# A change to a kernel

A Trainium2 kernel in raw Bass. Each change is traced through the code before it is run; then its result is given, and at the end why.

## The inputs

From the reference program:

~~~python
D_MODEL = 1024
BATCH = 1
SEQ = 512
DEPTH = 1
GRID_W = 64
CTX_LEN = 256
CHUNK = 128
RET_HEADS = 4
RET_DK = 128
RET_DV = 128
ML_HEADS = 4
ML_DH = 128
RET_W = RET_HEADS * RET_DK
RET_VW = RET_HEADS * RET_DV
ML_W = ML_HEADS * ML_DH
N_ML_GATES = 4 * ML_HEADS
FFN_HIDDEN = -((-8 * D_MODEL) // (3 * 256)) * 256
ROPE_BASE = 10000.0
EPS = 1e-6
IN_WIDTHS = (RET_W, RET_W, RET_VW, RET_VW, ML_W, ML_W, ML_W, ML_W, N_ML_GATES, D_MODEL, D_MODEL)
IN_COLS = sum(IN_WIDTHS)
DEPTH_2 = 4
N_MIXERS = 3
N_A = (DEPTH_2 + 2) // 3
N_B = (DEPTH_2 + 1) // 3
N_C = DEPTH_2 // 3
NORM_EPS = 1e-6
Q_BLOCK = 128
NEG_INF = -1e30
MOD_GAIN = 0.5
A_HEADS = 8
A_Q_RANK = 512
A_KV_RANK = 256
A_NOPE = 128
A_ROPE = 64
A_VDIM = 128
A_WIDTH = A_HEADS * A_VDIM
A_IN = A_Q_RANK + A_KV_RANK + A_ROPE + A_WIDTH
B_HEADS = 16
B_KV_HEADS = 4
B_GROUP = B_HEADS // B_KV_HEADS
B_HDIM = 64
B_WINDOW = 128
B_BLOCK = 128
B_WIDTH = B_HEADS * B_HDIM
B_KVW = B_KV_HEADS * B_HDIM
C_WIDTH = D_MODEL
def setup_inputs(seed=0):
    out = dict(first_inputs(seed))
    for name, value in second_inputs(seed + 1).items():
        if name != "x":
            out[name + "_2"] = value
    return out
def setup_inputs(seed=0):
    import zlib
    import numpy as np
    out = dict(_drawn_inputs(seed))
    spreads = {}
    factors = {'norm1_gain': 5.105,
     'norm2_gain': 8.0,
     'g_pre_2': 7.23,
     'g_post_2': 8.0,
     'a_g_q_2': 8.0,
     'a_g_kv_2': 8.0,
     'b_sink_2': 8.0,
     'c_conv_b_2': 5.258,
     'c_f_freq_2': 8.0}
    for name, (base, spread) in spreads.items():
        noise = np.random.default_rng([zlib.crc32(name.encode()), seed]).standard_normal(out[name].shape)
        drawn = base * np.exp(spread * noise) if base else spread * noise
        out[name] = __import__('jax').numpy.asarray(drawn.astype(out[name].dtype))
    for name, factor in factors.items():
        out[name] = (out[name] * factor).astype(out[name].dtype)
    return out
~~~

## The kernel

This version passes the check below. Parts that the changes do not touch are left out, as marked.

~~~python
import math
from collections import deque
from contextlib import ExitStack
import numpy as np
import concourse.bass as bass
from concourse import mybir
F32 = mybir.dt.float32
F32R = mybir.dt.float32r
ALU = mybir.AluOpType
ACT = mybir.ActivationFunctionType
AX = mybir.AxisListType
P = 128
D = 1024
KD = 8
NC_, NX = 256, 512
T = NC_ + NX
SEGS = ((0, NC_), (NC_, T))
CSEG, XSEG = SEGS[:1], SEGS[1:]
# ... lines 19 to 32 left out
        self.sem, self.n, self.at, self.counted = sem, 0, {}, False
# ... lines 34 to 48 left out
        self.free = deque((i, None) for i in range(n))
    def take(self):
        return Place(*self.free.popleft())
    def claim(self, i):
        x = next(x for x in self.free if x[0] == i)
        self.free.remove(x)
        return Place(*x)
    def drop(self, *places):
        for x in places:
            self.free.append((x.i, x))
# ... lines 59 to 61 left out
    def wait_ge(self, sem, n):
        if n > self.top.get(sem.name, 0):
            self.top[sem.name] = n
            if self.engine is not None:
                self.engine.wait_ge(sem, n)
# ... lines 67 to 73 left out
    def __init__(self, nk, rhs, src, groups, off, tok=0):
        self.nk, self.rhs, self.src, self.groups, self.off, self.tok = nk, rhs, src, groups, off, tok
        self.banks, self.blocks, self.warm = [], {}, []
def build_program(nc, I, O):
    ctx = ExitStack()
    made = [0]
    def sb(shape, dt=F32, name="t", stack=None):
        made[0] += 1
        return (stack or ctx).enter_context(nc.sbuf_tensor(f"{name}_{made[0]}", shape, dt))
    def sem(name):
        return ctx.enter_context(nc.semaphore(name))
# ... lines 85 to 95 left out
    def emptied(place):
        return place.prev.by.of(place.prev) if place.prev and place.prev.by else (pe.sem, 0)
# ... lines 98 to 113 left out
    MODX = sb([P, 144], name="modx")
    MODC = sb([P, 144], name="modc")
    COEF = sb([P, 160], name="coef")
    TMP = sb([P, NT, T], name="tmp")
# ... lines 118 to 124 left out
    wall = I["wall"]
# ... lines 126 to 133 left out
    HH = sb([P, KD, T], F32R, "hh", sH)
    HL = sb([P, KD, T], F32R, "hl", sH)
    H = (HH, HL)
# ... lines 137 to 145 left out
    CS = sb([P, 2, NX], name="cs", stack=s2)
# ... lines 147 to 163 left out
    CS2 = sb([P, 2, NX], name="cs2", stack=sX)
# ... lines 165 to 175 left out
    QR = sb([P, 2, 2, T], F32R, "qr", sM)
    QN1 = [sb([P, T], F32R, "qn", sM) for _ in range(2)]
    KN = [sb([P, 2, T], F32R, "kn", sM) for _ in range(2)]
# ... lines 179 to 181 left out
    Q2 = sb([P, 2, 2, T], F32R, "q2", sS)
    KG = [sb([P, 2, T], F32R, "kg", sS) for _ in range(2)]
# ... lines 184 to 203 left out
    WSLOT = [(WH[:, i, :], WL[:, i, :]) for i in range(NS)] + [(XH[:, i, :], XL[:, i, :]) for i in range(NS)]
    QN = ((HH[:, 7, :], HL[:, 7, :]), (QN1[0][:, :], QN1[1][:, :]))
    CQP = (HH[:, 0:4, :], HL[:, 0:4, :])
    CKP = (HH[:, 4:6, :], HL[:, 4:6, :])
    KR = (HH[:, 6, :], HL[:, 6, :])
# ... lines 209 to 211 left out
        a, _ = CAT[name]
        return cols[p0:p1, a + i:a + i + n]
    s_raw, s_mod, s_early = dmas("raw", NR), dmas("mod", NM), dmas("early", NE)
    s_cc, s_cols, s_cb, s_cs, s_mask, s_wd = (dmas(x)[0] for x in ("cc", "cols", "cb", "cs", "mask", "wd"))
    s_x, s_tmp, s_ptmp = dmas("x", KD), dmas("tmp", NT), dmas("ptmp", NT)
    s_ctx, s_cs2, s_out, s_fw = (dmas(x)[0] for x in ("ctx", "cs2", "out", "fw"))
    s_park = dict(zip((0, NC_), dmas("park", 2)))
    s_up, s_u = dmas("upark", NT), dmas("u", 6)
    s_w3, s_del, s_tab, s_tc = dmas("w3", 2), dmas("del", 2), dmas("tab", 4), dmas("times")[0]
    order = []
    banks, tmps = Ring(8), Ring(NT)
# ... lines 223 to 234 stand in the diff
    def block(tile, k, width=1):
        m = wt["at"] // 8
        let_go(m)
        ahead(min(m + AHEAD, wt["cap"]))
        assert wt["made"] > m
        tile.blocks[k] = (m, (wt["at"] % 8) * P)
        wt["end"][m] = (tile, k)
        wt["at"] += width
# ... lines 243 to 273 left out
        for _ in range(n):
# ... lines 275 to 305 left out
    def spread(main, extra):
        n, at = len(main), 0
        for i, f in enumerate(main):
            f()
            to = (i + 1) * len(extra) // n
# ... lines 311 to 324 stand in the diff
                pump(pumps)
                evac(g)
        return [lambda k=k: step(k) for k in range(nk)]
    def wide_stages(n, nk, rhs, src, groups, evac, off=0, warm=()):
        gs = [Tile(nk, rhs, src, groups, off) for _ in range(n)]
        gs[0].warm = warm
# ... lines 331 to 342 left out
        def __init__(self, n, wide, nk, rhs, sx, sc, stay=True):
# ... lines 344 to 368 left out
    def play(stages):
        for f in stages:
            f()
    def chunks_of(a, b):
        return [(c0, min(b, c0 + 512)) for c0 in range(a, b, 512)]
    def rms_stages(rid, X, src, a, b, width, nk):
        cs = chunks_of(a, b)
        bk = [banks.take() for _ in cs]
# ... lines 377 to 381 left out
        R = tmps.take()
# ... lines 383 to 416 left out
    tH = norm_stages(0, [[(s_x[k], "x")] for k in range(KD)], SEGS, (COEF[:, 8:16], COEF[:, 0:8]),
                     (MODC[:, 0:8], MODX[:, 0:8]), (dve, "coef1"), 0, R0, (act, ("rstd", 0)), None)
    h0 = tH
    qr, kr, pp, vbuf = Ring(2), Ring(2), Ring(5), Ring(2)
    SW64 = ((0, 64, 64), (64, 0, 64))
    SW32 = ((0, 32, 32), (32, 0, 32), (64, 96, 32), (96, 64, 32))
    SC = float(P) ** -0.5
    got = {}
    def v_stages(ph, pair):
        def evac(g):
            v = vbuf.take()
            got["v", ph, pair] = v
            for i in range(3):
                stage("evict", g, g.banks[i], ps[:, g.banks[i].i, :], V1[:, v.i, 2 * i:2 * i + 2, :].rearrange("p a b -> p (a b)"),
                      1.0, ("v", ph, pair, i), v)
                banks.drop(g.banks[i])
# ... lines 433 to 447 stand in the diff
        stage("rope_plain", g, b, ps[:, b.i, :], scale, j, m, dst, name, place)
        banks.drop(b)
        tmps.drop(j, m)
    def kq_stages(ph, h, rot):
# ... lines 452 to 502 left out
        rs, bk = {}, {}
# ... lines 504 to 541 left out
    for _ in range(6):
# ... lines 543 to 564 left out
        bk = [banks.take() for _ in range(2)]
# ... lines 566 to 643 left out
    for _ in range(6):
# ... lines 645 to 652 left out
        for _ in range(2):
# ... lines 654 to 670 left out
        for _ in range(2):
# ... lines 672 to 696 left out
        play(tile_stages(KD, H, mH, XSEG, ev_out(c), off=NC_, warm=() if c else [(None, 9)]))
# ... lines 698 to 701 left out
    R = rms_stages(1, F, x1, NC_, T, D, KD)
    tH = norm_stages(1, x1, XSEG, (COEF[:, 0:8],), (MODX[:, 24:32],), (dve, "coef2"), NC_, R, (act, ("rstd", 1)), (pe, last_tile["x1"]))
# ... lines 704 to 727 left out
    R = rms_stages(2, F, xf, NC_, T, D, KD)
# ... lines 729 to 736 left out
    def layer_in(l, tx, hfree):
        c0, c = 48 + 24 * l, 32 + 32 * l
# ... lines 739 to 744 left out
        R = rms_stages(10 + l, F, tx, 0, T, D, KD)
# ... lines 746 to 771 left out
        src = out_begin(l, tO, att_end, XSEG)
# ... lines 773 to 776 left out
        bk, R = [banks.take()], tmps.take()
# ... lines 778 to 786 left out
    def cross(before, l, first, leave, n):
        tO, att_end = before
        q = l - 1
        c0, c = 48 + 24 * l, 32 + 32 * l
        need(f"sh{l}")
        need(f"sc{l}")
        src = out_begin(q, tO, att_end, SEGS)
# ... lines 794 to 811 left out
        R = tmps.take()
        def rest(i):
            for k in range(KD):
                last.context(i, k)
# ... lines 816 to 861 left out
        at = {0: (COEF[:, c + 8:c + 16], MODC[:, c0:c0 + 8], (pe, last.ctx_tiles[5])), NC_: (COEF[:, c:c + 8], MODX[:, c0:c0 + 8], (pe, last.main_tiles[5]))}
# ... lines 863 to 904 left out
    def normed(l):
        sx, sc = ([(dve, ("H", (10 + l, a), k)) for k in range(KD)] for a in (NC_, 0))
        return sx, sc, list(zip(sx, sc))
    def silu_evac(l, c):
        def evac(g):
            t = [tmps.take() for _ in g.groups]
            stage("silu", l, c, g, t)
            banks.drop(*g.banks)
            tmps.drop(*t)
# ... lines 914 to 924 stand in the diff
            t = tmps.take()
            stage("exp", u, s, u["bk"][s], u["sm"], t)
            banks.drop(*u["bk"][s])
            u["t"].append(t)
# ... lines 929 to 941 left out
        def multiply(self):
# ... lines 943 to 946 left out
            if c == 0 and u["i"] == 0:
                self.ob = 13 - self.ob if self.n else 7
                self.n += 1
                u["box"]["b"] = banks.claim(self.ob)
            stage("value", u, c, n, p)
            self.ptr.drop(p)
            if 2 * c + n == len(u["keys"]) and u["done"]:
                stage("take", u)
                banks.drop(u["box"]["b"])
# ... lines 956 to 963 stand in the diff
            self.multiply()
            if n:
# ... lines 966 to 970 left out
            if n > 2:
                self.transpose(b, 2)
# ... lines 973 to 991 stand in the diff
    def mla(l, j, enter, with_ctx, att_free):
        cq_free[l] = att_free
        gr = SEGS if with_ctx else XSEG
# ... lines 995 to 999 left out
        tH, done = enter(gr, cq)
        def latent_norm(base, nk, segs, width, gain):
            a, b = segs[0][0], segs[-1][1]
            src = [[(act, ("cq", l, base + k, x)) for x, _ in segs] for k in range(nk)]
            R = rms_stages(("lat", l, base), CQ[:, base:base + nk], src, a, b, width, nk)
# ... lines 1005 to 1036 left out
        tq = [(dve, ("half", l, k)) for k in range(4)]
        tk = [(dve, ("half", l, 4 + k)) for k in range(2)]
        wt["six"] = 0
        free = [(dve, ("half", l, 6)), *att_free, *[(pe, ("w", m)) for m in slot_of if slot_of[m][0] >= NS]]
        ptr = Ring(4)
        att = Attend(ptr)
        vb, qrb, qn, kn = Ring(2), Ring(2), Ring(2), Ring(2)
        b2 = {}
        def make_v(pair):
            def evac(g):
                v = vb.take()
                b2["v", pair] = v
                for i in range(3):
# ... lines 1050 to 1063 stand in the diff
                    p = ring.take()
                    b2[key, h] = p
                    for i, (a, b) in enumerate(g.groups):
                        stage("split", g, g.banks[i], ps[:, g.banks[i].i, 0:b - a], dst[0][:, a:b], dst[1][:, a:b], None, (key, l, h, a), p,
# ... lines 1068 to 1077 stand in the diff
                bx = {}
                for i in range(n):
                    end = i == n - 1 and (q0 == 0 or not with_ctx)
                    v, q = b2["v", h // 2], b2["qr", h // 2]
                    att.push({"l": l, "kind": "mla", "h": h, "qt": q0 + 2 * i, "qts": (q0 + 2 * i, q0 + 2 * i + 1), "k1": k1, "i": i,
                              "keys": list(range(k1 // P)), "box": bx, "done": i == n - 1, "q0": q0, "n": n, "pair": h // 2,
# ... lines 1084 to 1102 stand in the diff
        return tO, (dve, ("take", l, 7, 0 if with_ctx else 2))
    def two_in(before, l, evac):
        sx, sc, tH = normed(l)
        first = Two(6, 3, KD, H, sx, sc)
        cross(before, l, first, evac, 6)
# ... lines 1108 to 1121 left out
    def swa(l, before, att_free):
        tH = two_in(before, l, lambda c: silu_evac(l, c))
        for c in range(6, 8):
            play(tile_stages(KD, H, tH, SEGS, silu_evac(l, c)))
        ptr = Ring(4)
        att = Attend(ptr)
        free = [*att_free, *tail_weights[l]]
        kb, qb = Ring(2), Ring(2)
        b2 = {}
        def make_v():
            def evac(g):
                for i in range(3):
                    stage("v_twice", l, g, g.banks[i], i, free)
                    banks.drop(g.banks[i])
            play(tile_stages(KD, H, tH, None, evac, tok=6))
        def make_k(n):
            def evac(g):
                p = kb.take()
                b2["kg", n] = p
# ... lines 1141 to 1158 stand in the diff
                bx = {}
                for i in range(2):
                    qt = q0 + i
                    j = qt - 2
                    b0, b1 = max(0, j - 1), min(3, j + 1)
                    keys = [0, 1] + ([] if qt < 2 else list(range(2 + b0, 3 + b1)))
                    end = q0 == 0 and i == 1
                    att.push({"l": l, "kind": "swa", "h": tile, "qt": qt, "i": i, "keys": keys, "box": bx, "done": i == 1, "q0": q0, "n": 2,
                              "pair": 0, "v": V4[:, :, tile // 2 * P:tile // 2 * P + P], "q": Q2[:, q.i, :, :], "k": [KG[x][:, k.i, :] for x in range(2)],
                              "scale": 0.125, "f0": 256, "w": P * len(keys),
# ... lines 1169 to 1174 stand in the diff
        make_k(0)
# ... lines 1176 to 1185 stand in the diff
        return tO, (dve, ("take", l, 7, 0))
    SEG = {1: (NC_, NX), 0: (0, NC_)}
    TAB = {1: HHf[:, 0:4096], 0: HHf[:, 4096:5120]}
# ... lines 1189 to 1196 left out
    def table(name, seg, g, k, c0, c1):
        n = SEG[seg][1]
        h = n // 2
        nk, width, base = (h // P, n, 0) if name == "fwd" else (n // P, h, 2 * (h // P) * n)
        at = base + (g * nk + k) * width
        return TAB[seg][:, at + c0:at + c1]
    def hyena(l, before, att_free):
# ... lines 1204 to 1235 left out
        tH = two_in(before, l, conv)
# ... lines 1237 to 1241 left out
        for base in range(6, 24, 6):
# ... lines 1243 to 1254 left out
        def spectra(m, following):
            seg = 1 - m // 4
            n = SEG[seg][1]
            nt = n // P
# ... lines 1259 to 1299 left out
        def convolve(m):
            seg, q = 1 - m // 4, m % 4
            a, n = SEG[seg]
            nt, h = n // P, n // 2
# ... lines 1304 to 1367 left out
        for _ in range(4):
# ... lines 1369 to 1396 left out
        tH = layer_in(0, tX, (pe, last_tile["ffn", 1]))
        play(wide_stages(3, KD, H, tH, gr, cq, warm=[(None, 22)]))
        return tH, None
    before = mla(0, 0, enter_0, True, start_free)
    before = swa(1, before, tail(0))
    before = hyena(2, before, tail(1))
# ... lines 1403 to 1406 left out
    before = mla(3, 1, enter_3, False, tail(2))
# ... lines 1408 to 1412 left out
    def wait_all(w, *marks):
        for m in marks:
            if m is None:
                continue
            if isinstance(m, Place):
                w.wait_ge(*emptied(m))
            elif isinstance(m, tuple) and isinstance(m[0], Signal):
                w.wait_ge(*m[0].of(m[1]))
            else:
                wait_all(w, *m)
# ... lines 1423 to 1426 left out
    def tensor_program(e, w):
# ... lines 1428 to 1431 left out
        def warm(place, *paced):
            w.wait_ge(*act.of("zeror"))
            w.wait_ge(*emptied(place))
            for mark, n in paced:
                wait_all(w, mark)
                for _ in range(n):
                    e.matmul(ps[:, place.i, :], zeror[:, :], onesr[:, 0:1].broadcast_to([P, 512]), start=True, stop=True)
# ... lines 1439 to 1458 left out
        def weights_at(g, k, width=1):
# ... lines 1460 to 1464 left out
            hi, lo = WSLOT[slot_of[m][0]]
# ... lines 1466 to 1470 left out
        def product(g, k):
# ... lines 1472 to 1475 left out
            for (a, b), p in zip(g.groups, g.banks):
                if k == 0:
                    w.wait_ge(*emptied(p))
                R = (g.rhs[0][:, k, a - g.off:b - g.off], g.rhs[1][:, k, a - g.off:b - g.off])
                x = mm3(ps[:, p.i, 0:b - a], L, R, k == 0, k == g.nk - 1)
            done(x, g, k, k == g.nk - 1)
        def tokens(g, k):
# ... lines 1483 to 1485 left out
            R = weights_at(g, k, 2)
            for i in range(g.tok):
                p = g.banks[i // 2]
                if k == 0:
                    w.wait_ge(*emptied(p))
# ... lines 1491 to 1494 left out
        def r_score(h, t, kb, qb, b, m):
# ... lines 1496 to 1498 left out
            w.wait_ge(*emptied(b))
            x = e.matmul(ps[:, b.i, :], K1[:, kb.i, t * P:t * P + P], Q1[:, qb.i, :], start=True, stop=True)
            x.then_inc(*pe.up(("r_score", h, t), *([kb, qb] if t == 5 else [])))
        def r_value(h, t, p, o, v):
            w.wait_ge(*dve.of(("p", 0, h, t)))
            w.wait_ge(*act.of(("v", 0, h // 2, t // 2)))
            if t == 0:
                w.wait_ge(*emptied(o))
# ... lines 1507 to 1509 left out
        def head_sq(f, scale, src, j, b):
            w.wait_ge(*act.of(("hsq", f)))
            w.wait_ge(*emptied(b))
            e.matmul(ps[:, b.i, :], ones[:, :], TMP[:, j.i, 0:NX], start=True, stop=True).then_inc(*pe.up(("hsq", f), j))
        def ml_cols(bk):
            w.wait_ge(*dve.of("ml_a"))
            w.wait_ge(*pool.of("ident"))
            for tt in range(6):
                p = bk[tt // 4]
                if tt % 4 == 0:
                    w.wait_ge(*emptied(p))
# ... lines 1521 to 1525 left out
        def ml_max(h, d, b):
            w.wait_ge(*dve.of("ml_max"))
            w.wait_ge(*emptied(b))
            e.matmul(ps[:, b.i, :], row(64 * d + h), MX[:, NC_:T], start=True, stop=True).then_inc(*pe.up(("ml_max", h, d)))
        def m_score(h, t, d, kb, qb, b, m, span):
# ... lines 1531 to 1534 left out
            w.wait_ge(*emptied(b))
            x = e.matmul(ps[:, b.i, :], K1[:, kb.i, t * P:t * P + P], Q1[:, qb.i, :], start=True, stop=True)
            x.then_inc(*pe.up(("m_score", h, t), *([kb, qb] if t == 5 else [])))
        def m_value(h, t, d, p, num, span, v):
            c0, c1, _ = span
            w.wait_ge(*dve.of(("p", 1, h, t, d)))
            w.wait_ge(*act.of(("v", 1, h // 2, t // 2)))
            if t == 0:
                w.wait_ge(*emptied(num))
# ... lines 1544 to 1546 left out
        def m_den(h, d, b, m):
            w.wait_ge(*dve.of(("ms", h, 5, d)))
            w.wait_ge(*emptied(b))
            e.matmul(ps[:, b.i, :], ones[:, :], PSUM_P[:, d, :], start=True, stop=True).then_inc(*pe.up(("m_den", h, d)))
        def m_out(h, d, num, m, b):
            w.wait_ge(*act.of("ml_floor"))
            w.wait_ge(*emptied(b))
            e.matmul(ps[:, b.i, :], row(64 * d + h), BC[:, NC_:T], start=True, stop=True).then_inc(*pe.up(("m_floor", h, d)))
        def out_sum(l, cs, bk, ja, summed_):
            a, b = cs[0]
            if l == 3:
                warm(bk[0], (None, idle_before["out"]))
            wait_all(w, summed_)
            w.wait_ge(*emptied(bk[0]))
            x = e.matmul(ps[:, bk[0].i, 0:b - a], ones[:, :], TMP[:, ja.i, a:b], start=True, stop=True)
# ... lines 1562 to 1569 stand in the diff
                q0 = u["qts"][s] * P
                w.wait_ge(*dve.of(("qr", l, h // 2)))
                w.wait_ge(*dve.of(("qn", l, h, NC_)))
                w.wait_ge(*dve.of(("kn", l, h, 0)))
                w.wait_ge(*dve.of(("kn", l, h, NC_)))
                w.wait_ge(*dve.of(("half", l, 6)))
                if q0 < NC_:
                    w.wait_ge(*dve.of(("qrc", l, h // 2)))
                    w.wait_ge(*dve.of(("qn", l, h, 0)))
                q = slice(q0, q0 + P)
                parts = [(psf[:, base + c0:base + min(u["k1"], c0 + 512)], c0, min(u["k1"], c0 + 512)) for c0 in range(0, u["k1"], 512)]
                for o, c0, c1 in parts:
# ... lines 1582 to 1592 stand in the diff
                w.wait_ge(*dve.of(("kgc", l, u["grp"])))
                q = u["q"][:, s, qt * P:qt * P + P]
                k = u["k"]
                o = psf[:, base + 256:base + 512]
                e.matmul(o, q, k[0][:, 0:NC_], start=True, stop=False)
                if qt >= 2:
                    w.wait_ge(*act.of("setup2"))
                    c0, c1, m0 = u["cols"]
# ... lines 1601 to 1609 stand in the diff
            last = 2 * c + n == len(u["keys"])
            for q in range(n):
                for s in range(2):
                    w.wait_ge(*dve.of(("prob", u["l"], u["h"], u["qt"], s)))
                    o = (2 * q + s) * P
                    x = e.transpose(ps[:, b.i, o:o + P], TMP[:, u["t"][s].i, (2 * c + q) * P:(2 * c + q + 1) * P], ident[:, :])
            x.then_inc(*pe.up(("turn", u["l"], u["h"], u["qt"], c), *(u["t"] if last else [])))
        def value(u, c, n, p):
            l, h, nk = u["l"], u["h"], len(u["keys"])
            b = u["box"]["b"]
            if c == 0 and u["i"] == 0:
                w.wait_ge(*emptied(b))
            w.wait_ge(*act.of(("pt", l, h, u["qt"], c)))
            for q in range(n):
                kt = u["keys"][2 * c + q]
                w.wait_ge(*act.of(("v2", l, u["pair"], kt // 2)))
# ... lines 1626 to 1628 left out
            x.then_inc(*pe.up(("value", l, h, u["qt"], c), p, *([u["vfree"]] if last and u["vfree"] else [])))
        def net_in(a, b, z, bk):
# ... lines 1631 to 1633 left out
            w.wait_ge(*emptied(bk))
            e.matmul(ps[0:64, bk.i, 0:n], FW[0:33, 0, :], TMP[0:33, z.i, 0:n], start=True, stop=True).then_inc(*pe.up(("net", a, 1), z))
        def net_2(a, n, j, bk):
            w.wait_ge(*act.of(("sine", a, 1)))
            w.wait_ge(*emptied(bk))
            e.matmul(ps[0:64, bk.i, 0:n], FW[:, 1, :], TMP[0:64, j.i, 0:n], start=True, stop=True).then_inc(*pe.up(("net", a, 2), j))
        def filter_(m, half, k, nt, bk, t, p, free):
# ... lines 1641 to 1643 left out
            w.wait_ge(*emptied(bk))
            x = e.matmul(ps[:, bk.i, :], H2[seg][half][:, k * P:k * P + P], W3[p.i][:, :], start=True, stop=True)
            x.then_inc(*pe.up(("filter", m, half, k), *([p] if half and k == nt - 1 else [])))
        def tab(m, half, b, g, bk, nt):
            w.wait_ge(*dve.of(("filt", m, half, nt - 1)))
            kr_ = kr_of(m)
            for k in range(nt):
                par, k2 = k // (nt // 2), k % (nt // 2)
                L = weights_at(g, k)
                if k2 == 0:
                    w.wait_ge(*emptied(bk[par]))
# ... lines 1655 to 1657 left out
            x.then_inc(*pe.up(("tab", m, half, b), *[("w", i) for i in ends.get((g, nt - 1), [])]))
        def z_turn(m, o, k, n, bk, sl, seg):
# ... lines 1660 to 1662 left out
            w.wait_ge(*emptied(bk))
# ... lines 1664 to 1668 left out
        def forward(m, o, f, seg, bk):
# ... lines 1670 to 1674 left out
            w.wait_ge(*emptied(bk))
# ... lines 1676 to 1681 left out
        def inverse(m, o, f, seg, ib):
            n = SEG[seg][1]
            h, nt = n // 2, n // P
# ... lines 1685 to 1703 left out
    def scalar_program(e, w):
# ... lines 1705 to 1758 left out
        def split(g, b, src, hi, lo, scale, name, place, extra=None):
# ... lines 1760 to 1962 left out
        def tables_fill(seg):
# ... lines 1964 to 1966 left out
            for name, nk, nb in (("fwd", h // P, 1), ("inv", 1, h // P)):
                w.wait_ge(*s_tab[2 * seg + (name == "inv")].of((name, seg)))
                for g in range(2):
                    for k in range(nk if name == "fwd" else nb):
                        for odd in range(2):
                            if name == "fwd":
                                dst, src = table(name, seg, g, k, h, n), table(name, seg, 1 - g, k, 0, h)
                            else:
                                dst, src = table(name, seg, g, k + nb, 0, h), table(name, seg, 1 - g, k, 0, h)
# ... lines 1976 to 1991 left out
    def vector_program(e, w):
# ... lines 1993 to 2058 left out
        def norm_b(gen, k, segs, B_, off, t, *last):
            for s, (a, b) in enumerate(segs):
# ... lines 2061 to 2063 left out
                if s == len(segs) - 1:
                    x.then_inc(*dve.up(("H", gen, k), t, *last))
        def weights_lo(m):
# ... lines 2067 to 2069 left out
            hi, lo = WSLOT[slot_of[m][0]]
            TT(lo, raw[:, m % NR, :], hi.bitcast(F32), ALU.subtract).then_inc(*wlo.up(m))
        def split(g, b, src, hi, lo, scale, name, place, extra=None):
            w.wait_ge(*act.of(name))
            if scale is None:
                x = TT(lo, src, hi.bitcast(F32), ALU.subtract)
            else:
                x = STT(lo, src, scale, hi.bitcast(F32), ALU.mult, ALU.subtract)
# ... lines 2078 to 2090 stand in the diff
        def rope_split(m, n, hi, lo, name, free):
            w.wait_ge(*act.of(name))
            TT(lo, TMP[:, m.i, 0:n], hi.bitcast(F32), ALU.subtract).then_inc(*dve.up(name, m))
        def rope_plain(g, b, src, scale, j, m, dst, name, place):
            rot, tm = TMP[:, j.i, 0:NX], TMP[:, m.i, 0:NX]
            wait_all(w, (act, ("rot", name)), (s_cs, "cs"), m)
            STT(tm, src, scale, CS[:, 0, :], ALU.mult, ALU.mult).then_inc(*dve.up(("rope0", name), b))
            TT(rot, rot, CS[:, 1, :], ALU.mult).then_inc(*dve.up(("rope1", name)))
            w.wait_ge(*dve.of(("rope1", name)))
            wait_all(w, place)
            TT(dst, tm, rot, ALU.add).then_inc(*dve.up(name, j, m))
# ... lines 2102 to 2110 left out
        def r_score(h, t, kb, qb, b, m):
            if t < 2:
                WDS = WD2[:, h % 2, :]
                wait_all(w, (dve, ("wd", h)), m)
                c1, c2 = 256 + 640 - P * t, P - P * t
                TT(TMP[:, m.i, 0:NX], WDS[:, c1:c1 + NX], WDS[:, c2:c2 + NX], ALU.add).then_inc(*dve.up(("rd", h, t)))
        def r_weigh(h, t, b, m, p):
            w.wait_ge(*pe.of(("r_score", h, t)))
            wait_all(w, p)
            c1 = 256 + 384 - P * (t - 2)
# ... lines 2121 to 2123 left out
            else:
                w.wait_ge(*dve.of(("wd", h)))
                TT(PP[:, p.i, :], WD2[:, h % 2, c1:c1 + NX], ps[:, b.i, :], ALU.mult).then_inc(*dve.up(("p", 0, h, t), b))
# ... lines 2127 to 2129 left out
        def ret_gate(c, g, b, t):
            tm = TMP[:, t.i, 0:NX]
            w.wait_ge(*act.of(("rg", c)))
            STT(tm, tm, 1.0, ps[:, b.i, :], ALU.add, ALU.mult).then_inc(*dve.up(("rg", c), b))
            w.wait_ge(*dve.of(("rg", c)))
            w.wait_ge(*dve.of(("hn", c)))
            STT(F[:, c, 0:NX], tm, 0.5, F[:, c, 0:NX], ALU.mult, ALU.mult).then_inc(*dve.up(("ret_y", c), t))
# ... lines 2137 to 2141 left out
        def both(dst, src, s0, o, name, *more):
            q = 64 + s0
            scan(dst[64:68, 0:NC_][:, ::-1], src[q:q + 4, 0:NC_][:, ::-1], 0.0, o).then_inc(*dve.up(name + "0"))
            scan(dst[0:4, :], src[s0:s0 + 4, :], 0.0, o)
            w.wait_ge(*dve.of(name + "0"))
            scan(dst[64:68, NC_:T][:, ::-1], src[q:q + 4, NC_:T][:, ::-1], dst[64:68, 0:1], o).then_inc(*dve.up(name, *more))
# ... lines 2148 to 2169 left out
        def m_score(h, t, d, kb, qb, b, m, span):
            c0, c1, dg = span
# ... lines 2172 to 2176 left out
        def m_weigh(h, t, d, b, m, p, span):
            c0, c1, dg = span
            tm = TMP[:, m.i, 0:NX]
            w.wait_ge(*act.of(("me", h, t, d)))
            if dg is not None:
                TT(tm[:, dg:dg + P], tm[:, dg:dg + P], MASK[:, d * P:d * P + P], ALU.mult).then_inc(*dve.up(("me", h, t, d)))
# ... lines 2183 to 2186 left out
        def m_sum(h, t, d, p0, p, span):
            c0, c1, _ = span
# ... lines 2189 to 2199 left out
        def m_out(h, d, num, m, b):
            tm = TMP[:, m.i, 0:NX]
# ... lines 2202 to 2222 left out
        def merge(c, u, t):
            for i in range(2):
                tm = TMP[:, t[i].i, 0:NX]
# ... lines 2226 to 2316 left out
        def score(u, s, bk, sm):
            l, h, qt = u["l"], u["h"], u["qt"]
# ... lines 2319 to 2321 left out
        def bias(u, sm):
            l, h, qt = u["l"], u["h"], u["qt"]
# ... lines 2324 to 2333 left out
        def weights_of(u, sm, t):
            l, h, qt = u["l"], u["h"], u["qt"]
# ... lines 2336 to 2351 left out
        def take(u):
            l, h, q0, n = u["l"], u["h"], u["q0"], u["n"]
            a, p = q0 * P, u["box"]["b"]
            w.wait_ge(*pe.of(("value", l, h, u["qt"], (len(u["keys"]) - 1) // 2)))
            for x, _ in u["segs"]:
                w.wait_ge(*dve.of(("silu", l, h, x)))
            if u["kind"] == "swa":
                for hh in range(2):
                    f = F[64 * hh:64 * hh + 64, h, a:a + n * P].rearrange("p (q c) -> p q c", c=P)
                    o = ps[64 * hh:64 * hh + 64, p.i, 0:256 * n].rearrange("p (q h c) -> p q h c", h=2, c=P)[:, :, hh, :]
                    x = TT(f, f, o, ALU.mult)
            else:
                x = TT(F[:, h, a:a + 256 * n], F[:, h, a:a + 256 * n], ps[:, p.i, 0:256 * n], ALU.mult)
            x.then_inc(*dve.up(("take", l, h, q0), p))
# ... lines 2366 to 2378 left out
        def conv3(c, g, t):
            cw, _ = CAT["conv_w"]
            for (a, b), p in zip(g.groups, g.banks):
                n, tm, pb = b - a, TMP[:, t.i, a:b], ps[:, p.i, :]
                w.wait_ge(*act.of(("cv", c, a)))
                STT(tm[:, 1:n], pb[:, 0:n - 1], cols[:, cw + c:cw + c + 1], tm[:, 1:n], ALU.mult, ALU.add).then_inc(*dve.up(("cw", c, a)))
                w.wait_ge(*dve.of(("cw", c, a)))
                x = STT(tm[:, 0:n - 1], pb[:, 1:n], cols[:, cw + 48 + c:cw + 49 + c], tm[:, 0:n - 1], ALU.mult, ALU.add)
                x.then_inc(*dve.up(("conv3", c, g.groups[0][0]), p))
# ... lines 2388 to 2429 left out
        def conv_out(m, o, n, seg, q, s0, gs, ib):
            h, nt = n // 2, n // P
            w.wait_ge(*pe.of(("inv", m, o, nt - 1)))
# ... lines 2433 to 2449 left out
        def z_out(l, m, a, n, q, s0):
            for c in range(2):
                i = 2 * q + c
                w.wait_ge(*dve.of(("conv", m, 1, c)))
# ... lines 2454 to 2460 stand in the diff
              "coef2": coef2, "ffn_gate": ffn_gate, "ffn_split": ffn_split, "ffn_out": ffn_out, "final_gain": final_gain, "setup2": setup2,
              "coef_in": coef_in, "coef_out": coef_out, "o_split": o_split, "out_square": out_square, "out_add": out_add, "rope_raw": rope_raw,
              "latent": latent, "silu": silu, "half": half, "score": score, "bias": bias, "weights_of": weights_of, "stack": stack, "take": take,
# ... lines 2464 to 2468 left out
    def pool_program(e, w):
# ... lines 2470 to 2504 left out
        def fw_in(free):
# ... lines 2506 to 2508 left out
            for a, b in SEGS:
                nt, at = (b - a) // P, a // P
                for k in range(nt):
                    odd, k2 = k // (nt // 2), k % (nt // 2)
                    for r in range(2):
                        c = t0 + at + 2 * k2 + r
                        e.dma_start(TC[64 * r:64 * r + 64, at + k:at + k + 1], I["cols"][odd:P:2, c:c + 1], allow_slow_non_contiguous=True).then_inc(*s_tc.up("tc", by=16))
# ... lines 2516 to 2530 left out
    def sync_program(e, w):
# ... lines 2532 to 2536 left out
        def coef1():
            w.wait_ge(*dve.of(("early", 15)))
            e.dma_start(CS[:, :, :], I["rope1"]).then_inc(*s_cs.up("cs", by=16))
            e.dma_start(MASK[:, :], I["mask"]).then_inc(*s_mask.up("mask", by=16))
        def weights(m):
            if m >= NR:
                w.wait_ge(*(pe.of(("w", m - NR)) if m - NR in plain else wlo.of(m - NR)))
                for dst, src in tile_parts(m):
                    e.dma_start(dst, src).then_inc(*s_raw[m % NR].up(m, by=16))
        def tile_parts(m):
            out, s = raw[:, m % NR, :], tiles[m]
            if isinstance(s, int):
                return [(out, wall[s])]
            if s[0] == "values":
                new = out.rearrange("p (k i c) -> p k i c", k=4, i=4)
                return [(new[:, :, 2 * i + n, :], wall[s[1 + i]][:, 128 * n:SLOT].rearrange("p (k c) -> p k c", c=64)[:, ::4, :]) for i in range(2) for n in range(2)]
# ... lines 2553 to 2558 stand in the diff
                    for i in range(2):
                        if s[0] == "long":
                            dst = out[64 * r:64 * r + 64, :].rearrange("p (b k f) -> p b k f", b=2, k=4)[:, :, 2 * odd + i, :]
                            src = wall[232 + 2 * s[1] + i][odd:P:2, 512 * r:512 * r + 256].rearrange("p (b f) -> p b f", b=2)
                        else:
                            dst = out[64 * r:64 * r + 64, (2 * i + odd) * P:(2 * i + odd + 1) * P]
                            src = wall[244][odd:P:2, 512 * i + 256 * r:512 * i + 256 * r + P]
# ... lines 2566 to 2570 left out
        def setup2(t):
            wait_all(w, (pe, last_tile["ffn", 1]))
            e.dma_start(CS2[:, :, :], I["rope2"]).then_inc(*s_cs2.up("cs2", by=16))
# ... lines 2574 to 2845 left out
~~~

## The check

Each version is built for the chip and then run in the instruction-level simulator with its race detector on. The run must end, and the outputs must be finite and agree with the reference within bounds. A version can fail by a data race, a semaphore race, a deadlock, NaN or inf, wrong values, a read of memory that it has not written, or a refusal by the build. The simulator fills memory that was never written with NaN and refuses most reads of bytes that still belong to an earlier tile.

## Change 1, to the kernel above

~~~diff
--- before.py
+++ after.py
@@ -223,12 +223,17 @@
     mring, smr = Ring(NM), Ring(4)
     def stage(kind, *args):
         order.append((kind, args))
-    tiles = [*range(33), 34, 35, 33, *range(36, 172), 172, 173, ("values", 174, 182), ("values", 175, 183),
+    def latent_tiles(base):
+        x = [*range(20)]
+        for o in (20, 40, 60):
+            x += [*range(o + 6, o + 10), *range(o, o + 6), *range(o + 10, o + 20)]
+        return [("list", base, tuple(x[i:i + 8])) for i in range(0, 80, 8)]
+    tiles = [*range(33), 34, 35, 33, *range(36, 146), *latent_tiles(146), *range(156, 172), 172, 173, ("values", 174, 182), ("values", 175, 183),
              176, 178, 177, 179, 181, 180, 184, 186, 185, 187, *range(188, 220), *(("blocks", 220, x) for x in (0, 8, 16)), ("long", 0), *(("blocks", 220, x) for x in (28, 40, 56)), ("long", 1),
              *(("blocks", 220, x) for x in (64, 80))]
     for x in (0, 1, 0, 1, 0, 1, 0):
         tiles += [("long", 0), ("long", 1)] if x else [("short",)]
-    tiles += range(248, wall.shape[0])
+    tiles += [*range(248, 271), *latent_tiles(271), *range(281, wall.shape[0])]
     wt = {"made": 0, "at": 0, "end": {}, "cap": len(tiles) - 1, "limit": len(tiles) - 1, "gone": 0, "six": 0}
     plain, slot_free, last_h = set(), {}, []
     slots, slot_of, held = deque((i, None) for i in range(NS)), {}, set()
@@ -311,14 +316,13 @@
             for x in extra[at:to]:
                 x()
             at = to
-    idle_before = {2: 14, ("lat", 0, 0): 12, ("lat", 3, 0): 12, "out": 9, "head": 10,
-                   ("tile", True, 0): 17, ("tile", False, 0): 14, ("tile", False, 1): 7}
-    def tile_stages(nk, rhs, src, groups, evac, off=0, tok=0, pumps=1, warm=()):
+    idle_before = {2: 14, ("lat", 0, 0): 12, ("lat", 3, 0): 12, "out": 9, "head": 10, "tile": 17}
+    def tile_stages(nk, rhs, src, groups, evac, off=0, tok=0, pumps=1, warm=(), at=()):
         g = Tile(nk, rhs, src, groups, off, tok)
         g.warm = warm
         def step(k):
             if k == 0:
-                g.banks = [banks.take() for _ in range(tok // 2 if tok else len(groups))]
+                g.banks = [banks.claim(i) for i in at] or [banks.take() for _ in range(tok // 2 if tok else len(groups))]
             block(g, k, 2 if tok else 1)
             stage("tokens" if tok else "product", g, k)
             if k == nk - 1:
@@ -433,15 +437,18 @@
         first = [(None, 12), ((act, ("rstd", 0)), 12), ((dve, ("H", 0, 0)), 8), ((dve, ("H", 0, 2)), 8), ((dve, ("H", 0, 4)), 8),
                  ((dve, ("H", 0, 6)), 8)] if (ph, pair) == (0, 0) else ()
         return tile_stages(KD, H, tH, None, evac, tok=6, warm=first)
-    def rope_stages(g, i, cs, cs_mark, scale, swap, hi, lo, name, free):
+    def rope_stages(g, i, cs, cs_mark, scale, swap, hi, lo, name, free, later):
         b = g.banks[i]
         a_, c_ = g.groups[i]
         j, m = tmps.take(), tmps.take()
         stage("rope", g, b, ps[:, b.i, 0:c_ - a_], cs, cs_mark, scale, swap, j, m, name)
         banks.drop(b)
-        tmps.drop(j)
-        stage("rope_split", m, c_ - a_, hi, lo, name, free)
-        tmps.drop(m)
+        def rest():
+            stage("rope_add", c_ - a_, cs, j, m, name)
+            tmps.drop(j)
+            stage("rope_split", m, c_ - a_, hi, lo, name, free)
+            tmps.drop(m)
+        later(rest)
     def rope_plain(g, i, scale, dst, name, place):
         b = g.banks[i]
         j, m = tmps.take(), tmps.take()
@@ -914,11 +921,20 @@
         return evac
     class Attend:
         def __init__(self, ptr):
-            self.ptr, self.before, self.chunk, self.nt, self.n = ptr, None, None, 0, 0
+            self.ptr, self.before, self.chunk, self.nt, self.n, self.rests = ptr, None, None, 0, 0, None
+        def spare(self):
+            if self.n == 0:
+                return ()
+            return 13 - self.ob, 5 - self.nt % 2, 4 + self.nt % 2
+        def later(self, f):
+            if self.before is None:
+                f()
+            else:
+                self.rests.append(f)
         def scores(self, u):
             u["sm"], u["bk"], u["t"] = smr.take(), [], []
             for s in range(2):
-                u["bk"].append((banks.claim(2 * s), banks.claim(2 * s + 1)))
+                u["bk"].append(tuple(banks.claim(2 * s + i) for i in range(1 if u["w"] == 256 else 2)))
                 stage("score", u, s, u["bk"][s], u["sm"])
             stage("bias", u, u["sm"])
         def exps(self, u, s):
@@ -956,8 +972,8 @@
                 for ring, place in u["drops"]:
                     ring.drop(place)
         def push(self, u):
-            b = self.before
-            self.before = u
+            b, rests = self.before, self.rests or ()
+            self.before, self.rests = u, []
             n = (len(b["keys"]) + 1) // 2 if b else 0
             if u:
                 self.scores(u)
@@ -973,19 +989,24 @@
             if u:
                 self.exps(u, 1)
                 self.normalise(u)
+            for f in rests:
+                f()
         def flush(self):
             self.push(None)
             self.multiply()
-    def stacked(g, i, dst, name, free):
+    def stacked(g, i, dst, name, free, later):
         a, b = g.groups[i]
         bank = g.banks[i]
         if a == NC_:
             j, m = tmps.take(), tmps.take()
             stage("rope", g, bank, ps[:, bank.i, 0:NX], CS2, (s_cs2, "cs2"), None, SW32, j, m, name)
             banks.drop(bank)
-            tmps.drop(j)
-            stage("stack", None, None, TMP[:, m.i, 0:NX], m, dst[:, :, a:b], name, free)
-            tmps.drop(m)
+            def rest():
+                stage("rope_add", NX, CS2, j, m, name)
+                tmps.drop(j)
+                stage("stack", None, None, TMP[:, m.i, 0:NX], m, dst[:, :, a:b], name, free)
+                tmps.drop(m)
+            later(rest)
         else:
             stage("stack", g, bank, ps[:, bank.i, 0:b - a], None, dst[:, :, a:b], name, free)
             banks.drop(bank)
@@ -1050,14 +1071,14 @@
                     stage("evict", g, g.banks[i], ps[:, g.banks[i].i, :], V2[:, v.i, 2 * i:2 * i + 2, :].rearrange("p a b -> p (a b)"),
                           1.0, ("v2", l, pair, i), (v, free))
                     banks.drop(g.banks[i])
-            play(tile_stages(2, CKP, tk, None, evac, tok=6))
+            play(tile_stages(2, CKP, tk, None, evac, tok=6, at=att.spare()))
         def make_qr(pair):
             def evac(g):
                 q = qrb.take()
                 b2["qr", pair] = q
                 for i, (a, b) in enumerate(g.groups):
-                    stacked(g, i, QR[:, q.i, :, :], ("qr" if a == NC_ else "qrc", l, pair), (q, free))
-            play(tile_stages(4, CQP, tq, gr, evac, warm=() if pair else [(None, 9)]))
+                    stacked(g, i, QR[:, q.i, :, :], ("qr" if a == NC_ else "qrc", l, pair), (q, free), att.later)
+            play(tile_stages(4, CQP, tq, gr, evac, warm=() if pair else [(None, 9)], at=att.spare() and ((1, 3) if with_ctx else att.spare()[1:2])))
         def make_qk(h):
             def into(dst, key, ring):
                 def evac(g):
@@ -1068,10 +1089,18 @@
                               free + [hlast])
                         banks.drop(g.banks[i])
                 return evac
-            i = h % 2
-            play(tile_stages(4, CQP, tq, gr, into(QN[i], "qn", qn)))
-            play(tile_stages(2, CKP, tk, SEGS, into((KN[0][:, i, :], KN[1][:, i, :]), "kn", kn)))
+            i, at = h % 2, att.spare()
+            yield play(tile_stages(4, CQP, tq, gr, into(QN[i], "qn", qn), at=at[2 - len(gr):2]))
+            at = att.spare()
+            at = at if with_ctx else at[0:1] + at[2:3]
+            yield play(tile_stages(2, CKP, tk, SEGS, into((KN[0][:, i, :], KN[1][:, i, :]), "kn", kn), at=at[0:2]))
+        def beside_head(h):
+            if h < 7:
+                yield from make_qk(h + 1)
+            if h < 6:
+                (make_v if h % 2 else make_qr)(h // 2 + 1)
         def attend_head(h):
+            between = beside_head(h)
             for q0, n, k1 in ((2, 2, T), (0, 1, NC_)):
                 if q0 == 0 and not with_ctx:
                     continue
@@ -1084,19 +1113,17 @@
                               "v": V2[:, v.i, :, h % 2 * P:h % 2 * P + P], "qr": QR[:, q.i, h % 2, :], "scale": float(192) ** -0.5, "f0": 0, "w": k1, "segs": gr,
                               "free": [b2["qn", h], b2["kn", h]] + ([q] if h % 2 else []) if end else [],
                               "ptfree": free, "vfree": v if h % 2 and end else None, "drops": [(vb, v)] if h % 2 and end else []})
+                    for _ in range(1 if with_ctx else 2 - i):
+                        next(between, None)
             qn.drop(b2["qn", h])
             kn.drop(b2["kn", h])
             if h % 2:
                 qrb.drop(b2["qr", h // 2])
         make_qr(0)
         make_v(0)
-        make_qk(0)
+        for _ in make_qk(0):
+            pass
         for h in range(8):
-            if h + 1 < 8:
-                make_qk(h + 1)
-            if h % 2 and h < 6:
-                make_qr(h // 2 + 1)
-                make_v(h // 2 + 1)
             attend_head(h)
         att.flush()
         tO = [[(dve, ("take", l, h, 2))] + ([(dve, ("take", l, h, 0))] if with_ctx else []) for h in range(8)]
@@ -1141,18 +1168,18 @@
                 dst = [KG[x][:, p.i, :] for x in range(2)]
                 for i, (a, b) in enumerate(g.groups):
                     if a == NC_:
-                        rope_stages(g, i, CS2, (s_cs2, "cs2"), None, SW32, dst[0][:, a:b], dst[1][:, a:b], ("kg", l, n), (p, free))
+                        rope_stages(g, i, CS2, (s_cs2, "cs2"), None, SW32, dst[0][:, a:b], dst[1][:, a:b], ("kg", l, n), (p, free), att.later)
                     else:
                         stage("split", g, g.banks[i], ps[:, g.banks[i].i, 0:b - a], dst[0][:, a:b], dst[1][:, a:b], None, ("kgc", l, n), p, free)
                         banks.drop(g.banks[i])
-            play(tile_stages(KD, H, tH, SEGS, evac))
+            play(tile_stages(KD, H, tH, SEGS, evac, at=att.spare()[0:2]))
         def make_q(n):
             def evac(g):
                 q = qb.take()
                 b2["q2", n] = q
                 for i, (a, b) in enumerate(g.groups):
-                    stacked(g, i, Q2[:, q.i, :, :], ("q2" if a == NC_ else "q2c", l, n), (q, free))
-            play(tile_stages(KD, H, tH, SEGS, evac))
+                    stacked(g, i, Q2[:, q.i, :, :], ("q2" if a == NC_ else "q2c", l, n), (q, free), att.later)
+            play(tile_stages(KD, H, tH, SEGS, evac, at=att.spare()[0:2]))
         def attend_tile(tile):
             q, k = b2["q2", tile], b2["kg", tile // 2]
             for q0 in (2, 4, 0):
@@ -1169,6 +1196,10 @@
                               "cols": (NC_ + b0 * P, NC_ + (b1 + 1) * P, (b0 + 1 - j) * P), "grp": tile // 2, "segs": SEGS,
                               "free": [q] + ([k] if tile % 2 else []) if end else [],
                               "ptfree": free, "vfree": None, "drops": []})
+                    if qt == 3 and tile < 7:
+                        make_q(tile + 1)
+                    if qt == 5 and tile % 2 == 0 and tile < 6:
+                        make_k(tile // 2 + 1)
             qb.drop(q)
             if tile % 2:
                 kb.drop(k)
@@ -1176,10 +1207,6 @@
         make_q(0)
         make_v()
         for tile in range(8):
-            if tile + 1 < 8:
-                make_q(tile + 1)
-            if tile % 2 == 0 and tile < 6:
-                make_k(tile // 2 + 1)
             attend_tile(tile)
         att.flush()
         tO = [[(dve, ("take", l, h, q0)) for q0 in (2, 4, 0)] for h in range(8)]
@@ -1562,8 +1589,7 @@
             x.then_inc(*pe.up(("osum", l, a), ja))
         def score(u, s, bk, sm):
             l, h = u["l"], u["h"]
-            w.wait_ge(*emptied(bk[0]))
-            w.wait_ge(*emptied(bk[1]))
+            wait_all(w, bk)
             base = bk[0].i * 512
             if u["kind"] == "mla":
                 i = h % 2
@@ -1582,11 +1608,11 @@
                     mm3(o, (QN[i][0][:, q], QN[i][1][:, q]), (KN[0][:, i, c0:c1], KN[1][:, i, c0:c1]), True, False)
                     e.matmul(o, u["qr"][:, q], KR[0][:, c0:c1], start=False, stop=False)
                 for o, c0, c1 in parts:
-                    x = e.matmul(o, u["qr"][0:64, q], KR[1][0:64, c0:c1], start=False, stop=True)
+                    x = e.matmul(o, u["qr"][:, q], KR[1][:, c0:c1], start=False, stop=True)
             else:
                 qt = u["qt"]
-                if qt == 2 and s == 0:
-                    warm(bk[0], (None, idle_before["tile", h == 0, h % 2]))
+                if qt == 2 and h == 0 and s == 0:
+                    warm(bk[0], (None, idle_before["tile"]))
                 w.wait_ge(*dve.of(("q2", l, h)))
                 w.wait_ge(*dve.of(("q2c", l, h)))
                 w.wait_ge(*dve.of(("kg", l, u["grp"])))
@@ -1601,9 +1627,9 @@
                     o2 = psf[:, base + 512:base + 512 + c1 - c0]
                     e.matmul(o2, q, k[0][:, c0:c1], start=True, stop=False)
                     e.matmul(o2, identr[:, :], MSK2[:, m0:m0 + c1 - c0], start=False, stop=False)
-                x = e.matmul(o, q[0:64, :], k[1][0:64, 0:NC_], start=False, stop=True)
+                x = e.matmul(o, q, k[1][:, 0:NC_], start=False, stop=True)
                 if qt >= 2:
-                    x = e.matmul(o2, q[0:64, :], k[1][0:64, c0:c1], start=False, stop=True)
+                    x = e.matmul(o2, q, k[1][:, c0:c1], start=False, stop=True)
             x.then_inc(*pe.up(("score", l, h, u["qt"], s), *(u["free"] if s else [])))
         def turn(u, c, n, b, p):
             w.wait_ge(*emptied(b))
@@ -2078,13 +2104,15 @@
             x.then_inc(*dve.up(name, b))
         def rope(g, b, src, cs, cs_mark, scale, swap, j, m, name):
             n = src.shape[1]
-            rot, tm = TMP[:, j.i, 0:n], TMP[:, m.i, 0:n]
+            tm = TMP[:, m.i, 0:n]
             wait_all(w, (act, ("rot", name)), cs_mark, m)
             if scale is None:
                 x = TT(tm, src, cs[:, 0, :], ALU.mult)
             else:
                 x = STT(tm, src, scale, cs[:, 0, :], ALU.mult, ALU.mult)
             x.then_inc(*dve.up(("rope0", name), b))
+        def rope_add(n, cs, j, m, name):
+            rot, tm = TMP[:, j.i, 0:n], TMP[:, m.i, 0:n]
             TT(rot, rot, cs[:, 1, :], ALU.mult).then_inc(*dve.up(("rope1", name)))
             w.wait_ge(*dve.of(("rope1", name)))
             TT(tm, tm, rot, ALU.add).then_inc(*dve.up(("roped", name), j))
@@ -2454,7 +2482,7 @@
                 w.wait_ge(*dve.of(("silu", l, i, a)))
                 TT(F[:, i, a:a + n], F[:, i, a:a + n], US[1 - m // 4][s0.i][:, c, :], ALU.mult).then_inc(*dve.up(("z_out", m, c), *([s0] if c else [])))
         do = {"begin": begin, "early": early, "mod": mod, "modsum": modsum, "cond2s": cond2s, "coef1": coef1, "norm_a": norm_a,
-              "norm_b": norm_b, "weights_lo": weights_lo, "split": split, "rope": rope, "rope_split": rope_split,
+              "norm_b": norm_b, "weights_lo": weights_lo, "split": split, "rope": rope, "rope_add": rope_add, "rope_split": rope_split,
               "rope_plain": rope_plain, "decay": decay, "r_score": r_score, "r_weigh": r_weigh, "head_scale": head_scale, "ret_gate": ret_gate,
               "ml_logf": ml_logf, "ml_scan": ml_scan, "ml_cols": ml_cols, "m_score": m_score, "m_weigh": m_weigh, "m_sum": m_sum,
               "m_out": m_out, "ml_gate": ml_gate, "y_split": y_split, "merge": merge, "merge_split": merge_split, "residual1": residual1,
@@ -2553,6 +2581,14 @@
             if s[0] == "blocks":
                 t, c = s[1] + s[2] // 8, s[2] % 8 * P
                 return [(out[:, 0:SLOT - c], wall[t][:, c:SLOT])] + ([(out[:, SLOT - c:SLOT], wall[t + 1][:, 0:c])] if c else [])
+            if s[0] == "list":
+                runs = []
+                for i, x in enumerate(s[2]):
+                    if runs and x == runs[-1][1] + runs[-1][2] and x % 8:
+                        runs[-1][2] += 1
+                    else:
+                        runs.append([i, x, 1])
+                return [(out[:, P * i:P * (i + n)], wall[s[1] + x // 8][:, x % 8 * P:(x % 8 + n) * P]) for i, x, n in runs]
             parts = []
             for odd in range(2):
                 for r in range(2):
~~~

### Trace

1. Hunks in the diff's order.
   - `latent_tiles` permutes the weight stream at wall tiles 146 to 155 and 271 to 280.
   - `idle_before` loses its per-tile keys; `tile_stages` gains `at`, a list of claimed banks.
   - `rope_stages` and `stacked` put `rope_add`, the split or stack, and the drops of `j`, `m` into `rest`, given to `later`.
   - `Attend` gains `rests`, `spare` and `later`; `scores` claims one bank per side when `w` is 256.
   - `make_v`, `make_qr`, `make_qk`, `make_k` and `make_q` take `at` and now run between pushes.
   - Tensor `score` uses `wait_all(w, bk)`, and the low-part matmuls grow from 64 to 128 partitions.
   - Vector `rope` is cut in two; sync gains the `"list"` DMA kind.

2. Does the permuted weight stream match the new consumption? Block counts are 4 for qr, 4 for v (nk 2, width 2), 6 for qk. Old order: qr0 0-3, v0 4-7, qk0 8-13, qk1 14-19, qk2 20-25, qr1 26-29, v1 30-33, qk3 34-39, then the same period of 20. New order: qr0, v0, qk0; head 0 gives qk1, qr1; head 1 gives qk2, v1; head 2 gives qk3, qr2. From block 20 that reads 26-29, 20-25, 30-33, 34-39, exactly `o + 6..o + 9`, `o..o + 5`, `o + 10..o + 19`. Head 5 takes qk6, v3 and head 6 takes qk7, ending at 80. A v pair lands at new positions 30,31 and 32,33, so no width-2 read crosses a tile. Ten tiles replace ten, so later indices hold. The second base fits the shape: 248 plus 8 output tiles plus 15 input tiles (1856 columns, 15 groups of 8 blocks) is 271.

3. Does the `"list"` DMA place the bytes right? Third tile: entries 16,17,18,19,26,27,28,29. Runs are [0,16,4] and [4,26,4]. The second reads `wall[base + 3][:, 256:768]` into `out[:, 512:1024]`. The test `x % 8` cuts a run at every wall tile, so no source crosses a row's end. Each part increments `s_raw[m % NR]` by 16 under `m`, in the same loop that the four-part `"values"` tiles use; the wait for `m` therefore counts every part.

4. Can `spare` name a bank still held? After the first push `self.n` is 0, so `at` is empty and every slice of it is empty; `banks.take()` serves. Afterwards `ob` is 6 or 7, and `13 - self.ob` is the other output bank, whose `take` and drop were staged when its box was done, before the next unit toggled `ob`. The other two names are banks 4 and 5. The transposition's claim and drop are in lines left out. The score banks are dropped in `exps`, inside the push. With context, `make_qr` claims (1, 3) after the third unit, whose `w` is 256, and both are free. Without context it has one group and `spare()[1:2]` gives one bank. qn without context gets `at[1:2]`; kn gets `at[0:1] + at[2:3]`, two distinct banks. Counts match groups everywhere, and `make_v` gets three for `tok=6`.

5. Is data order on the reused banks kept? `product` and `tokens` wait `emptied(p)` at k 0. For a rope bank the release is `dve.up(("rope0", name), b)`, after a wait on ACT's `rot`, so both readers are behind it. When the next T-wide score takes banks 1 and 3, `wait_all(w, bk)` walks the tuple, reaches each `Place`, and waits `emptied`. That closes the removed `bk[1]` wait too.

6. Does a 256-wide score need its second bank? mla: k1 256 yields one part at `base..base + 256`. swa: qt below 2 has keys [0, 1], so w is 256 and `o` is `base + 256..base + 512`, ending at the bank's 512 floats; `o2` is only for qt at least 2, where w is 512 or more. The softmax readers are left out, but the range `f0` plus `w` stays in one bank.

7. Are deferred rests staged before their consumers? With context, `next` runs once per unit: unit 1 makes qn, unit 2 kn, unit 3 qr or v. qr1, made after head 0's last push, has its rest run at the end of head 1's first push; head 2 is its first reader. Without context `2 - i` gives two steps, then one, three in all, with the same margin. swa: `make_q(tile + 1)` follows qt 3 and finishes at qt 4's push; `make_k` follows qt 5 and finishes at qt 0's. Both precede the next tile. Before any push `before` is None and `f()` runs at once. `flush` also runs leftover rests.

8. Do the slot rings run dry? `qrb` holds 2: qr2 is taken during head 2, after qr0 was dropped at the end of head 1. `vb`: v2 is taken after head 3's last push, and v0's drop is staged in head 2. qn and kn hold h and h + 1 only. `kb` and `qb` behave alike. `tmps` now keeps `j` and `m` over one push beside up to three exponent tiles, so five. NT is not printed; this stays unsettled but is modest.

9. Does cutting `rope` lose an order on VectorE? The Trainium skill's Vector page says same-engine read-after-write needs a semaphore. `rope_add` multiplies `rot`, whose ACT write was waited for in `rope` on that same queue, then waits for `rope1`. That count comes after `rope0` on the same signal, so `tm` is covered as well. `("roped", name)` still releases `j`; ACT's split still follows it. `rope_add` is registered in the vector `do`. Other callers of `rope_stages` would need `later`; none are printed.

10. Are partitions 64 to 127 of the low key part sound? In swa the split and `rope_split` write `dst[1][:, a:b]` over all 128 partitions; the four swaps of SW32 cover them all, and `k[0]` already multiplied all of `q`, so keys are duplicated. The added term is low query times low key, a tiny correction towards the exact product. In mla `KR[1]` is `HL[:, 6, :]`, covered by the wait on `("half", l, 6)`; its writer is left out. If only half were rewritten, the rest would be finite normalised low parts against low queries, still tiny. One contraction of 128 rows is legal.

11. Does a wait cycle arise? Every engine follows `order`, and each moved stage waits only on marks staged earlier, including qr's slot, released by the preceding head's score. The `warm` keyed `"tile"` exists in the new dictionary.

12. Forecast: the printed lines close every bank, slot and weight-order doubt. The riskiest new access is the projection into banks 1 and 3 beside the 256-wide scores, closed by the one-bank claim and `wait_all(w, bk)`. The residual doubt is the unprinted NT and the `half` writer. A pass is expected.

Verdict before the run: it passes the check (chance of passing: 80 in 100).

### Result

The version passed the check.

## Why change 1 passed

A near version deadlocked:

~~~text
DeadlockException: Deadlock detected!
simulate(): machine quiescent with 64 timeline(s) still parked — deadlock:
  core 0 I-1222: parked on SemWait { wait: SyncWait { sync_type: semaphore, id: 102, ant_name: Some("dve_stage_done"), wait_mode: sem_ge_imm, wait_value: Some(1040), wait_reg: None }, receive_overhead_ns: 8 }
  core 0 I-16730: parked on SemWait { wait: SyncWait { sync_type: semaphore, id: 102, ant_name: Some("dve_stage_done"), wait_mode: sem_ge_imm, wait_value: Some(876), wait_reg: None }, receive_overhead_ns: 29 }
~~~

From that version to this one:

~~~diff
--- before.py
+++ after.py
@@ -224,10 +224,15 @@
     def stage(kind, *args):
         order.append((kind, args))
-    tiles = [*range(33), 34, 35, 33, *range(36, 172), 172, 173, ("values", 174, 182), ("values", 175, 183),
+    def latent_tiles(base):
+        x = [*range(20)]
+        for o in (20, 40, 60):
+            x += [*range(o + 6, o + 10), *range(o, o + 6), *range(o + 10, o + 20)]
+        return [("list", base, tuple(x[i:i + 8])) for i in range(0, 80, 8)]
+    tiles = [*range(33), 34, 35, 33, *range(36, 146), *latent_tiles(146), *range(156, 172), 172, 173, ("values", 174, 182), ("values", 175, 183),
              176, 178, 177, 179, 181, 180, 184, 186, 185, 187, *range(188, 220), *(("blocks", 220, x) for x in (0, 8, 16)), ("long", 0), *(("blocks", 220, x) for x in (28, 40, 56)), ("long", 1),
              *(("blocks", 220, x) for x in (64, 80))]
     for x in (0, 1, 0, 1, 0, 1, 0):
         tiles += [("long", 0), ("long", 1)] if x else [("short",)]
-    tiles += range(248, wall.shape[0])
+    tiles += [*range(248, 271), *latent_tiles(271), *range(281, wall.shape[0])]
     wt = {"made": 0, "at": 0, "end": {}, "cap": len(tiles) - 1, "limit": len(tiles) - 1, "gone": 0, "six": 0}
     plain, slot_free, last_h = set(), {}, []
@@ -1093,7 +1098,6 @@
             if h < 7:
                 yield from make_qk(h + 1)
-            if h % 2 and h < 6:
-                make_qr(h // 2 + 1)
-                make_v(h // 2 + 1)
+            if h < 6:
+                (make_v if h % 2 else make_qr)(h // 2 + 1)
         def attend_head(h):
             between = beside_head(h)
@@ -2578,4 +2582,12 @@
                 t, c = s[1] + s[2] // 8, s[2] % 8 * P
                 return [(out[:, 0:SLOT - c], wall[t][:, c:SLOT])] + ([(out[:, SLOT - c:SLOT], wall[t + 1][:, 0:c])] if c else [])
+            if s[0] == "list":
+                runs = []
+                for i, x in enumerate(s[2]):
+                    if runs and x == runs[-1][1] + runs[-1][2] and x % 8:
+                        runs[-1][2] += 1
+                    else:
+                        runs.append([i, x, 1])
+                return [(out[:, P * i:P * (i + n)], wall[s[1] + x // 8][:, x % 8 * P:(x % 8 + n) * P]) for i, x, n in runs]
             parts = []
             for odd in range(2):
~~~

The easiest place to break was the deferred half of the rope. `push` stages `self.scores(u)` first and runs `for f in rests: f()` last, so a projection made between pushes gets its `rope_add` and `stack` only at the end of the next push. If that push is the first reader, its score waits for a mark that VectorE raises only after softmax stages which need that same score. The rule behind this is that each engine works in the order of `order`, to which `stage` appends; the loops that walk it are left out.

The near version ran `make_qr(h // 2 + 1)` after an odd head's last unit. At h = 1 it made pair 1 there, and the next push was head 2's first unit, whose `score` waits `dve.of(("qr", l, h // 2))`. The `stack` that raises this mark stood behind that push's softmax: a cycle. The message lists two of 64 parked timelines, both waiting on `dve_stage_done`, at 1040 and 876, which fits a score that waits for VectorE. It names neither engine nor mark, so which of the two is the score, if either, is not shown; the VectorE stage opposite it would wait on the tensor engine's count, and no such line is listed.

Here `(make_v if h % 2 else make_qr)(h // 2 + 1)` makes pair 1 after head 0's last unit. Its rest runs in head 1's first push, a whole head before head 2 reads it. `make_v` may stay late, since its `evict` is not deferred. `latent_tiles` and the `"list"` DMA make the weight stream follow that order.

On a chip. No chip run of this version is shown, and a pass in the simulator leaves that open.

The trace in hindsight. Step 7 decided it: qr1 made after head 0, its rest run in head 1's first push, head 2 the first reader. That is exactly the margin the near version lacked. Step 2's recount holds too: the blocks read 26-29, 20-25, 30-33, 34-39 and end at 80.

No step's conclusion is false, but step 12 says too much with "the printed lines close every bank, slot and weight-order doubt": steps 4 and 8 had left the transposition's banks and NT to lines left out.

Step 4 rested on left-out lines for the transposition's banks, step 8 for NT and v0's drop, and step 10 for the writer behind `half`. The 8 output tiles in step 2 come from no printed line. The pass settles for this simulator run that the rings and banks suffice and the values agree; it does not measure how small the added low-by-low term is. Step 11 asserted the absence of a cycle briefly, resting on step 7.

To carry over. When part of a producer is deferred to the end of the next push, check that this push's own opening stages do not read its result. When the production order moves, recount the weight stream against it.
